# A change to a kernel

A Trainium2 kernel in Tile for eight cores. Each change is traced through the code before it is run; then its result is given, and at the end why.

## The inputs

From the reference program:

~~~python
D_MODEL = 1024
BATCH = 1
SEQ = 1024
DEPTH = 1
N_META = 16
BLOCK_Q = 128
EPS = 1e-6
NEG_INF = -1e30
SSM_WIDTH = D_MODEL // 2
SSM_GROUP = 16
SSM_GROUPS = SSM_WIDTH // SSM_GROUP
SSM_STATE = 64
DT_MIN = 1e-3
DT_MAX = 1e-1
ATT_HEADS = 4
QK_DIM = 64
V_DIM = 2 * QK_DIM
ATT_WIDTH = ATT_HEADS * V_DIM
QK_COLS = ATT_HEADS * 2 * QK_DIM
IN_COLS = SSM_WIDTH + 2 * QK_COLS + ATT_WIDTH + 2 * D_MODEL
SPLITS = (SSM_WIDTH,
          SSM_WIDTH + QK_COLS,
          SSM_WIDTH + 2 * QK_COLS,
          SSM_WIDTH + 2 * QK_COLS + ATT_WIDTH,
          SSM_WIDTH + 2 * QK_COLS + ATT_WIDTH + D_MODEL)
D_FF = ((8 * D_MODEL // 3 + 127) // 128) * 128
CONV_W = 3
kernel_name = 'hybrid_s5_diffattn_convffn_block'
~~~

## The kernel

This version passes the check below. Parts that the changes do not touch are left out, as marked.

~~~python
import math
from contextlib import ExitStack
import concourse.bass as bass
from concourse import mybir
BF = mybir.dt.bfloat16
F32 = mybir.dt.float32
HF = mybir.dt.float16
AF = mybir.ActivationFunctionType
ALU = mybir.AluOpType
AX = mybir.AxisListType
ALL = ("core_a", "core_b", "hbm")
GROUPS = [list(range(8))]
EPS = 1e-6
# ... lines 14 to 26 left out
def bc(ap, axis, n):
    a = ap.unsqueeze(axis)
    shape = list(a.shape)
    shape[axis] = n
    return a.broadcast_to(shape)
def kernel(tc, ins, outs):
    nc = tc.nc
    ET = mybir.EngineType
    region = ExitStack()
    region.enter_context(tc.manual_schedule(engines={ET.Activation, ET.SP, ET.Pool, ET.DVE, ET.PE}))
    out = outs[0]
    V, S, G, T = nc.vector, nc.scalar, nc.gpsimd, nc.tensor
    sy = nc.sync
    ds = bass.ds
    SET_EXP = "natural_log_exp_and_others"
    SET_GELU = "gelu_apprx_tanh_and_others"
    x = ins["x"][0]
    meta = ins["meta_tokens"]
    w_in = ins["w_in"][0]
    st = ExitStack()
    const = st.enter_context(tc.tile_pool(name="const", bufs=1))
    wp = st.enter_context(tc.tile_pool(name="wp", bufs=1))
    early = ExitStack()
    e1 = early.enter_context(tc.tile_pool(name="early1", bufs=1))
    mid = ExitStack()
    ep = mid.enter_context(tc.tile_pool(name="mid", bufs=1, side="right"))
    ek = mid.enter_context(tc.tile_pool(name="midk", bufs=2, side="right"))
    ident = const.tile([128, 128], BF, name="ident")
    identh = const.tile([128, 128], HF, name="identh")
    ones_bf = const.tile([128, 128], BF, name="ones_bf")
    pA = const.tile([128, 8], F32, name="pA")
    pB = const.tile([128, 8], F32, name="pB")
    pD = const.tile([128, 10], F32, name="pD")
# ... lines 60 to 65 stand in the diff
    xown_m = const.tile([64, 2, 1024], BF, name="xown_m")
    xown_h = const.tile([2, 1024], BF, name="xown_h")
    hown = const.tile([128, 8, 2, 65], HF, name="hown")
    sigs = const.tile([128, 8, 130], HF, name="sigs")
    siga = const.tile([128, 8, 130], HF, name="siga")
    ysend = const.tile([128, 8, 2, 65], BF, name="ysend")
    yrecv = const.tile([128, 8, 2, 65], BF, name="yrecv")
    asend8 = const.tile([128, 8, 65], BF, name="asend8")
    arecv = const.tile([128, 8, 65], BF, name="arecv")
    KB = 1024
    rec = wp.tile([128, 8, 1024], HF, name="rec", offset=20 * KB)
# ... lines 77 to 81 left out
    wst = e1.tile([128, 8, 384], BF, name="wst")
    wqkvh = e1.tile([128, 8, 448], HF, name="wqkvh")
# ... lines 84 to 89 left out
    hnT = e1.tile([128, 8, 1040], HF, name="hnT")
    wu = e1.tile([128, 8, 64], BF, name="wu")
    w_g = e1.tile([128, 8, 2048], BF, name="w_g")
    Wt = e1.tile([128, 4, 28, 16], BF, name="Wt")
    TB = e1.tile([128, 4, 2, 8, 16], BF, name="TB")
    pa = e1.tile([128, 28, 16], F32, name="pa")
    pb = e1.tile([128, 28, 16], F32, name="pb")
    pag = [e1.tile([128, 8, 16], F32, name="pag%d" % i) for i in range(2)]
# ... lines 98 to 101 left out
    prD = ep.tile([10, 128], BF, name="prD")
# ... lines 103 to 106 left out
    crow = ep.tile([64, 2, 2, 64], BF, name="crow")
    S.dma_start(out=prA[:], in_=ins["norm1_g"][0].rearrange("(m p) -> m p", p=128))
    pid = nc.partition_id()
    par = pid % 2
    opar = 1 - par
# ... lines 112 to 115 left out
    G.affine_select(out=ident[:], in_=ident[:], compare_op=ALU.not_equal, fill=1.0, base=0,
                    pattern=[[-1, 128]], channel_multiplier=1)
# ... lines 118 to 148 left out
    wk = w_in.rearrange("(k p) n -> p k n", p=128)
    sy.dma_start(out=xb[:], in_=xv[ds(pid // 4, 1), ds(pid % 4, 1)].rearrange("a b n d -> (a b n) d"))
    for t in range(3):
        sy.dma_start(out=wst[:, :, 128 * t:128 * t + 128], in_=wk[:, :, ds(512 + 512 * t + head * 128, 128)])
    for o in range(2):
        sy.dma_start(out=xm[8 * o:8 * o + 8, :], in_=mv[ds(par if o == 0 else opar, 1)][0])
    sy.dma_start(out=wu[:], in_=wk[:, :, ds(pid * 64, 64)])
    for h2 in range(2):
        sy.dma_start(out=bre[64 * h2:64 * h2 + 64], in_=ins["ssm_b_re"][0].rearrange("g s c -> s g c"))
        sy.dma_start(out=bim[64 * h2:64 * h2 + 64], in_=ins["ssm_b_im"][0].rearrange("g s c -> s g c"))
    sy.dma_start(out=crow[:, 0], in_=bc(ins["ssm_c_re"][0].rearrange("g c s -> (g c) s"), 1, 2))
    sy.dma_start(out=crow[:, 1], in_=bc(ins["ssm_c_im"][0].rearrange("g c s -> (g c) s"), 1, 2))
    sy.dma_start(out=prC[0:66, :], in_=ins["conv_w"][0].rearrange("j (m p) -> (j m) p", p=128))
    sy.dma_start(out=prC[66:88, :], in_=ins["conv_b"][0].rearrange("(m p) -> m p", p=128))
    sy.dma_start(out=prC[88:96, :], in_=ins["norm2_g"][0].rearrange("(m p) -> m p", p=128))
    sy.dma_start(out=prC[96:100, :], in_=ins["ssm_glu_b"][0].rearrange("(m p) -> m p", p=128))
    sy.dma_start(out=prC[100:101, :], in_=ins["subln_g"][:, :])
    xs = x.rearrange("(s two) d -> two s d", two=2)
    for a in range(2):
        sy.dma_start(out=xown_m[:, a, :], in_=xs[a, ds(pid * 64, 64)])
    sy.dma_start(out=hal_d[0, :, :], in_=meta[14:16, :])
# ... lines 170 to 175 stand in the diff
    V.tensor_copy(identh[:], ident[:])
    c01 = ep.tile([128, 2], F32, name="c01")
    V.memset(c01[:, 0:1], 0.0)
    V.memset(c01[:, 1:2], 1.0)
    V.tensor_copy(pf[:], c01[:, ds(par, 1)])
    opf = ep.tile([128, 1], F32, name="opf")
    V.tensor_scalar(opf[:], pf[:], -1.0, 1.0, op0=ALU.mult, op1=ALU.add)
# ... lines 183 to 186 left out
    V.tensor_copy(sl[:], slp[:, ds(head, 1)])
# ... lines 188 to 191 left out
    V.tensor_scalar(posB[:, 0:4], bc(nn[:, 0], 1, 4), pf[:], None, op0=ALU.add)
    V.tensor_scalar(posB[:, 4:8], bc(nn[:, 0], 1, 4), opf[:], None, op0=ALU.add)
    V.tensor_scalar(ind[:], nn[:], 15.0, None, op0=ALU.is_gt)
    V.tensor_scalar(tmp1[:], pf[:], -2.0, -15.0, op0=ALU.mult, op1=ALU.add)
# ... lines 196 to 199 left out
    masks = ep.tile([128, 2, 128], BF, name="masks")
# ... lines 201 to 212 left out
    pp = ps1.enter_context(tc.psum_pool(name="pp1", bufs=2))
    def ptile(pool, shape, dt, tag, bufs=None):
        return pool.tile(shape, dt, name=tag, tag=tag, **({"bufs": bufs} if bufs else {}))
    n1g = pA[:]
    n2g = pC[:, 88:96]
    glub = pC[:, 96:100]
    are = pB[:, 0:4]
    aim = pB[:, 4:8]
    dcol = pD[:, 0:4]
    kT = ep.tile([68, 2, 1040], HF, name="kT")
    qT = ep.tile([68, 2, 520], HF, name="qT")
    vt = ep.tile([128, 9, 192], BF, name="vt")
    hmeta = ep.tile([128, 8, 16], HF, name="hmeta")
    NP = lambda b: 16 if b == 8 else 128
    col0 = lambda b: (b // 4) * 520 + 8 + 128 * (b % 4)
    state = {}
    def norm(src, P, i):
        ss = ek.tile([128, 1], F32, name="ss")
        rr = ek.tile([128, 1], F32, name="rr")
        S.activation(sqj[:P, :], src[:P, :], AF.Square, accum_out=ss[:P, :])
        S.activation(rr[:P, :], ss[:P, :], AF.Ln, scale=1.0 / 1024, bias=epst[:P, :])
# ... lines 234 to 240 stand in the diff
    def fetch(b):
        R = (par if b < 4 else opar) * 4 + b % 4
        src = rec[:, ds(R, 1), :].rearrange("p a (k t) -> p (a k) t", k=8)
        return V.tensor_copy(hnT[:, :, col0(b):col0(b) + 128], src)
    def project(b):
# ... lines 246 to 252 stand in the diff
        state[b] = (P, n0, own, qps)
    def qk_norm(bs):
        P = NP(bs[0])
        nz = 4 if len(bs) == 1 else 6
        sq2 = scr[:, 0:384].rearrange("p (a d) -> p a d", a=6)
        s4 = ek.tile([128, 6], F32, name="s4")
        spans = []
        for b, o in zip(bs, (0, 4)):
            _, n0, own, qps = state[b]
            n = 4 - n0
            qv = qps[:, 0:256].rearrange("p (a d) -> p a d", a=4)
            spans.append((b, n0, o, n, qps, qv))
            S.activation(sq2[:P, o:o + n], qv[:P, n0:4], AF.Square)
        V.tensor_reduce(s4[:P, 0:nz], sq2[:P, 0:nz], axis=AX.X, op=ALU.add)
        for b, n0, o, n, qps, qv in spans:
            S.copy(vt[:P, b, :], qps[:P, 256:448])
        S.activation(s4[:P, 0:nz], s4[:P, 0:nz], AF.Ln, scale=1.0 / 64, bias=epst[:P, :])
        S.activation(s4[:P, 0:nz], s4[:P, 0:nz], AF.Exp, scale=-0.5)
        for b, n0, o, n, qps, qv in spans:
            V.tensor_tensor(qk_ext[:P, b, n0:4, 0:64], qv[:P, n0:4], bc(s4[:P, o:o + n], 2, 64), op=ALU.mult)
        tq = ptile(pp, [68, 6, 128], HF, "tq", 2)
        for b, n0, o, n, qps, qv in spans:
# ... lines 275 to 278 left out
    def qk_out(bs):
# ... lines 280 to 284 left out
        else:
            c0 = col0(bs[0])
            V.tensor_scalar(qT[:, :, c0:c0 + 128], tq[:, 0:2, :], gqk[:], None, op0=ALU.mult)
            V.tensor_copy(kvo[:, :, :, c0:c0 + 128], tq[:, 2:6, :].rearrange("p (o j) s -> p o j s", o=2))
    tp = norm(xb, 128, 0)
# ... lines 290 to 303 left out
    G.tensor_tensor(wqkvh[:, :, 384:448], wu[:], bc(n1g, 2, 64), op=ALU.mult)
# ... lines 305 to 311 left out
    Sel = ep.tile([128, 4, 224], BF, name="Sel")
    G.memset(Sel[:], 0.0)
    for m in range(4):
        G.tensor_copy(Sel[:, m, 96:128], ident[:, m:128:4])
    G.tensor_copy(E_sw[:], IJ[:, ds(par, 1), :].squeeze(1))
    def outer2(dst, e0, a0, e1_, a1, n, sub, e, A, B):
# ... lines 318 to 323 stand in the diff
    dt_ = ep.tile([128, 4], F32, name="dt_")
    adt = ep.tile([128, 4], F32, name="adt")
    th = ep.tile([128, 4], F32, name="th")
    rnd = ep.tile([128, 4], F32, name="rnd")
    th8 = ep.tile([128, 4], F32, name="th8")
    mag = ep.tile([128, 4, 44], F32, name="mag")
# ... lines 330 to 332 left out
    rot = ep.tile([128, 2, 4, 130], F32, name="rot", tag="rot")
    rotC, rotS = rot[:, 0], rot[:, 1]
    scr3 = scr[:].rearrange("p (g e) -> p g e", g=4)
    def fold(k):
        if k in (2, 5):
            S.activation(wqkvh[:, k, 0:384], wst[:, k, :], AF.Copy, scale=n1g[:, k:k + 1])
        else:
            V.tensor_scalar(wqkvh[:, k, 0:384], wst[:, k, :], n1g[:, k:k + 1], None, op0=ALU.mult)
    S.activation(dt_[:], ldt[:], AF.Exp)
# ... lines 342 to 355 left out
    for g in range(2):
        V.tensor_scalar(Pt[:, g, :], EX[:], th[:, g:g + 1], ph0[:], op0=ALU.mult, op1=ALU.add)
    V.tensor_scalar(rnd[:], th8[:], MAGIC, MAGIC, op0=ALU.add, op1=ALU.subtract)
    for g in range(2, 4):
        V.tensor_scalar(Pt[:, g, :], EX[:], th[:, g:g + 1], ph0[:], op0=ALU.mult, op1=ALU.add)
    V.tensor_tensor(th8[:], th8[:], rnd[:], op=ALU.subtract)
    V.tensor_scalar(sc44, Pt[:], MAGIC, MAGIC, op0=ALU.add, op1=ALU.subtract)
# ... lines 363 to 366 left out
    tp = norm(xm, 16, 1)
    for g in range(4):
        V.tensor_scalar(rotS[:, g, :], nvec[:], th8[:, g:g + 1], None, op0=ALU.mult)
    V.tensor_scalar(scr3, rotS, MAGIC, MAGIC, op0=ALU.add, op1=ALU.subtract)
    V.tensor_copy(hmeta[:], tp[:, :, 0:16])
    V.tensor_tensor(rotS, rotS, scr3, op=ALU.subtract)
    V.tensor_copy(hnT[:].rearrange("p k (o s) -> p k o s", o=2)[:, :, :, 0:8],
                  tp[:, :, 0:16].rearrange("p k (o s) -> p k o s", o=2))
    V.scalar_tensor_tensor(rotC, in0=rotS, scalar=-1.0, in1=rotS, op0=ALU.mult, op1=ALU.max)
# ... lines 376 to 411 stand in the diff
    G.tensor_scalar(lbr[64:128, :], Qt[64:128, :, 36], -1.0, None, op0=ALU.add)
    G.tensor_scalar(lbi[0:64, :], Qt[0:64, :, 36], -1.0, None, op0=ALU.mult)
    G.tensor_copy(lbi[64:128, :], Pt[64:128, :, 36])
    G.tensor_tensor(f_r[:], lbr[:], are, op=ALU.mult)
    G.tensor_tensor(t4[:], lbi[:], aim, op=ALU.mult)
    G.tensor_tensor(f_r[:], f_r[:], t4[:], op=ALU.add)
    G.tensor_tensor(f_r[:], f_r[:], den[:], op=ALU.mult)
    G.tensor_tensor(f_i[:], lbi[:], are, op=ALU.mult)
    G.tensor_tensor(t4[:], lbr[:], aim, op=ALU.mult)
    G.tensor_tensor(f_i[:], f_i[:], t4[:], op=ALU.subtract)
    G.tensor_tensor(f_i[:], f_i[:], den[:], op=ALU.mult)
    G.tensor_tensor(bbr[:], bre[:], bc(f_r[:], 2, 16), op=ALU.mult)
    G.tensor_tensor(t64[:], bim[:], bc(f_i[:], 2, 16), op=ALU.mult)
    G.tensor_tensor(bbr[:], bbr[:], t64[:], op=ALU.subtract)
    G.tensor_tensor(bbi[:], bim[:], bc(f_r[:], 2, 16), op=ALU.mult)
    G.tensor_tensor(t64[:], bre[:], bc(f_i[:], 2, 16), op=ALU.mult)
    G.tensor_tensor(bbi[:], bbi[:], t64[:], op=ALU.add)
    G.tensor_scalar(crs[:], c_r[:], sgn[:], None, op0=ALU.mult)
    G.tensor_scalar(cis[:], c_i[:], sgn[:], None, op0=ALU.mult)
    G.tensor_copy(CC[0:64], c_r[0:64])
    G.tensor_scalar(CC[64:128], c_i[64:128], -1.0, None, op0=ALU.mult)
    G.tensor_tensor(Pm[:], Pt[:, :, 0:28], bc(dmask[:], 1, 4), op=ALU.mult)
    G.tensor_tensor(Qm[:], Qt[:, :, 0:28], bc(dmask[:], 1, 4), op=ALU.mult)
    for g in range(4):
        PB, QB = Pt[:, g, 28:36], Qt[:, g, 28:36]
        outer2(TB[:, g, 0], PB, bbr[:, g], QB, bbi[:, g], 8, False, G, *pag)
        outer2(TB[:, g, 1], PB, bbi[:, g], QB, bbr[:, g], 8, True, G, *pag)
    for g in range(4):
# ... lines 440 to 450 stand in the diff
    qk_norm((1, 5))
    project(2)
    project(6)
    qk_out((0, 4))
    fetch(3)
    fetch(7)
    qk_norm((2, 6))
    project(3)
    project(7)
    qk_out((1, 5))
    lamp = ep.tile([64, 2], F32, name="lamp")
    V.tensor_tensor(lamp[:], pD[0:64, 6:10:2], pD[0:64, 7:10:2], op=ALU.mult)
    ones_f = ep.tile([64, 128], F32, name="ones_f")
    V.memset(ones_f[:], 1.0)
    lps = ptile(pp, [128, 2], F32, "w", 1)
    T.matmul(lps[:], lhsT=ones_f[:], rhs=lamp[:], start=True, stop=True)
    lame = ep.tile([128, 2], F32, name="lame")
    S.activation(lame[:], lps[:], AF.Exp)
    V.tensor_tensor(nlam[:], lame[:, 1:2], lame[:, 0:1], op=ALU.subtract)
    V.tensor_scalar(nlam[:], nlam[:], -(0.8 - 0.6), None, op0=ALU.add)
    tpc_ = ptile(pp, [128, 102], BF, "w", 1)
    T.transpose(tpc_[:, 0:101], prC[:], ident[0:101, 0:101])
# ... lines 473 to 513 stand in the diff
        u_m = ep.tile([2, 4, 8, 16], BF, name="u_m")
        ups = w_([128, 8, 64], F32)
        for o in range(2):
            for m in range(4):
                for i in range(4):
                    T.matmul(ups[:, m * 2 + o, :], lhsT=Sel[:, m, 96 - 32 * i:224 - 32 * i],
                             rhs=vt[:, 4 * o + i, 128:192], start=(i == 0), stop=(i == 3))
        S.copy(u_sb[:].rearrange("p g t c -> p t g c"), ups[:].rearrange("p t (g c) -> p t g c", g=4))
        upm = w_([2, 8, 64], F32)
        for o in range(2):
            for m in range(4):
# ... lines 525 to 530 stand in the diff
            T.transpose(tu[:, g, 2:130], u_sb[:, g].rearrange("p t c -> p (t c)"), ident[:])
        V.tensor_copy(U[:], tu[:, :, 0:130])
    BT = ep.tile([128, 4, 2, 128], BF, name="BT")
    Mt = ep.tile([128, 4, 128], BF, name="Mt")
    zt = ep.tile([128, 4, 130], F32, name="zt")
    zs = ep.tile([128, 4, 130], F32, name="zs", tag="zy")
    Rt = ep.tile([128, 4, 130], F32, name="Rt")
    V1 = ep.tile([128, 4, 131], BF, name="V1")
    V2 = ep.tile([128, 4, 131], BF, name="V2")
    def ssm2():
        tpb = w_([128, 8, 128], BF)
        for g in range(4):
            for z in range(2):
                T.transpose(tpb[:, 2 * g + z, :], TB[:, g, z].rearrange("p a b -> p (a b)"), ident[:])
        S.copy(BT[:].rearrange("p g z s -> p (g z) s"), tpb[:])
        for gg in range(2):
            xp = w_([128, 2, 130], F32)
            xw = w_([128, 2, 130], F32)
            for g2 in range(2):
                g = 2 * gg + g2
                T.matmul(xp[:, g2, :], lhsT=BT[:, g, 0, :], rhs=U[:, g, :], start=True, stop=True)
                T.matmul(xw[:, g2, :], lhsT=BT[:, g, 1, :], rhs=U[:, g, :], start=True, stop=True)
# ... lines 553 to 559 stand in the diff
            for a in range(2):
                for m in range(4):
# ... lines 562 to 611 stand in the diff
    def att_meta():
        msf = ptile(p2, [128, 5, 2, 16], F32, "g", 1)
        for i in range(-1, 4):
            M = 8 if i < 0 else 128
            q0 = 0 if i < 0 else 8 + 128 * i
            for j in range(2):
                T.matmul(msf[:M, i + 1, j, :], lhsT=qT[:, j, q0:q0 + M], rhs=kv[:, j, :, 0:8], start=True, stop=(i >= 0))
                if i < 0:
                    T.matmul(msf[:M, 0, j, :], lhsT=ident[:M, :M], rhs=masks[:M, :, 0:8], start=False, stop=True)
        V.tensor_copy(msS[0:8, 0], msf[0:8, 0])
# ... lines 622 to 694 stand in the diff
        T.transpose(to[:, :M], on[:M, :], ident[:M, :M])
        if i < 0:
            V.tensor_scalar(asend8[:, 0, 0:1], to[:, 7:8], sub02[:], None, op0=ALU.mult)
        else:
            V.tensor_scalar(asend8[:, 2 * i:2 * i + 2, 1:65], to[:].rearrange("p (r s) -> p r s", r=2), sub02[:], None,
                            op0=ALU.mult)
# ... lines 701 to 729 stand in the diff
    late = ExitStack()
    lp = late.enter_context(tc.tile_pool(name="late", bufs=1, reuse_waits="tile"))
    lr = late.enter_context(tc.tile_pool(name="lateR", bufs=1, side="right", reuse_waits="tile"))
    ps4 = ExitStack()
    p4 = ps4.enter_context(tc.psum_pool(name="pp4", bufs=5, reuse_waits="tile"))
    p4d = ps4.enter_context(tc.psum_pool(name="pp4d", bufs=3, reuse_waits="tile"))
    w_up = []
    for c in range(11):
        t = lp.tile([128, 8, 2, 256], BF, name="w_up%d" % c, offset=8 * KB * c)
        for z in range(2):
            sy.dma_start(out=t[:, :, z, :], in_=wup[:, :, z, 256 * c:256 * c + 256])
        w_up.append(t)
    wdv = ins["w_down"][0].rearrange("(k p) n -> p k n", p=128)
    w_dn = []
    for c in range(2):
        t = lr.tile([128, 22, 512], BF, name="w_dn%d" % c)
        sy.dma_start(out=t[:], in_=wdv[:, :, 512 * c:512 * c + 512])
        w_dn.append(t)
# ... lines 748 to 755 left out
    r2 = lp.tile([128, 130], F32, name="r2", offset=B0 + 12000)
    hb = lp.tile([128, 4], F32, name="hb", offset=B0 + 12544)
    fin = lp.tile([128, 1024], BF, name="fin", offset=B0 + 12576)
    lk = lambda shape, dt, name, off, sz: [lp.tile(shape, dt, name="%s%d" % (name, i), offset=B0 + off + sz * i)
                                           for i in range(3)]
    am_ = lk([128, 3, 130], BF, "am", 12576, 800)
    sgt_ = lk([128, 130], BF, "sgt", 15040, 288)
# ... lines 763 to 769 stand in the diff
        V.tensor_scalar(dst[:], dst[:], 0.5, 0.5, op0=ALU.mult, op1=ALU.add)
    yv = yrecv[:].rearrange("p (t z) a s -> p t z (a s)", z=2)
    V.tensor_tensor(y512[:], yv[:, :, 0, :], yv[:, :, 1, :], op=ALU.add)
    for m in range(4):
        zp = ptile(p4, [128, 130], F32, "a")
        for k in range(4):
            T.matmul(zp[:], lhsT=w_glu[:, k, 128 * m:128 * m + 128], rhs=y512[:, k, :], start=(k == 0), stop=(k == 3))
        sgt = sgt_[m % 2]
# ... lines 778 to 784 stand in the diff
        for m in range(a, b):
            for k in range(4):
                T.matmul(so[:, m - a, :], lhsT=w_so[:, k, 128 * m:128 * m + 128], rhs=y2[:, k, :], start=(k == 0), stop=(k == 3))
        V.tensor_tensor(mix[:, a:b, :], so[:, 0:n, :], sigs[:, a:b, :], op=ALU.mult)
    for t, (a, b) in enumerate(trip):
        n = b - a
        ao = ptile(p4, [128, 3, 130], F32, "a")
# ... lines 792 to 796 left out
        V.tensor_tensor(am[:, 0:n, :], ao[:, 0:n, :], siga[:, a:b, :], op=ALU.mult)
        V.tensor_tensor(mix[:, a:b, :], mix[:, a:b, :], am[:, 0:n, :], op=ALU.add)
    for (a, b) in trip:
        n = b - a
        op_ = ptile(p4, [128, 3, 130], F32, "a")
        for m in range(a, b):
            o2 = op_[:, m - a, :].rearrange("p (a s) -> p a s", a=2)
            f = slice(128 * m, 128 * m + 128)
            for k in range(8):
                T.matmul(op_[:, m - a, :], lhsT=w_o[:, k, f], rhs=mix[:, k, :], start=(k == 0), stop=False)
            for z in range(2):
                T.matmul(o2[:, z, 1:65], lhsT=xown_m[:, z, f], rhs=ident[0:64, 0:64], start=False, stop=False)
            T.matmul(o2[:, :, 0], lhsT=xown_h[:, f], rhs=ident[0:2, 0:2], start=False, stop=True)
        V.tensor_copy(h2T[:, a:b, :].rearrange("p m (s a) -> p m a s", a=2),
                      op_[:, 0:n, :].rearrange("p m (a s) -> p m a s", a=2))
        S.activation(h2s[:, a:b, :], h2T[:, a:b, :], AF.Square)
# ... lines 813 to 821 stand in the diff
    ups = {}
    def ffn_up(m):
        wt = w_up[m // 2]
        c0 = (m % 2) * 128
        ap_ = ptile(p4, [128, 2, 130], F32, "a")
        for z in range(2):
            for k in range(8):
                T.matmul(ap_[:, z, :], lhsT=wt[:, k, z, c0:c0 + 128], rhs=h2g[:, k, :], start=(k == 0), stop=(k == 7))
        cv = cv_[m % 3]
        S.activation(cv[:], ap_[:, 0, 2:130], AF.Identity, scale=cw(2, m), bias=pC[:, 66 + m:67 + m])
        V.scalar_tensor_tensor(cv[:], in0=ap_[:, 0, 1:129], scalar=cw(1, m), in1=cv[:], op0=ALU.mult, op1=ALU.add)
        V.scalar_tensor_tensor(cv[:], in0=ap_[:, 0, 0:128], scalar=cw(0, m), in1=cv[:], op0=ALU.mult, op1=ALU.add)
        ups[m] = (ap_, cv)
    def ffn_act(m):
        ap_, cv = ups[m]
        gl = gl_[m % 3]
        S.activation(gl[:], cv[:], AF.Gelu_apprx_tanh)
# ... lines 839 to 845 left out
    for c, (c0, n) in enumerate(((0, 512), (512, 256), (768, 256))):
        dp = ptile(p4d, [128, 512], F32, "d")
        for m in range(n // 128):
            f = c0 // 128 + m
            T.matmul(dp[:, 128 * m:128 * m + 128], lhsT=h2T[:, f, 2:130], rhs=ident[:], start=(m == 0), stop=False,
                     skip_group_check=True)
# ... lines 852 to 856 left out
        with tc.collective(replica_groups=GROUPS, shared_outs=[ev], sems=1, stream="out%d" % c) as cc:
            (sem,) = cc.sems
            inc = cc.remote_dma_broadcast_einops(ev, fin[:, c0:c0 + n], remote_sem=sem, repeat="R p f -> S p R f")
            cc.wait_inc(sem, inc, acquire=[ev])
        sy.dma_start(out=ov[:, :, c0:c0 + n], in_=ev)
# ... lines 862 to 865 left out
~~~

## The check

Each version is built for the chip and then run in the instruction-level simulator with its race detector on. The run must end, and the outputs must be finite and agree with the reference within bounds. A version can fail by a data race, a semaphore race, a deadlock, NaN or inf, wrong values, a read of memory that it has not written, or a refusal by the build. The simulator fills memory that was never written with NaN and refuses most reads of bytes that still belong to an earlier tile. Tile gives a tile its slot at its first write; tiles of one tag take their slots in the order in which the code first writes them, while other ready work may be reordered; a deadlock over slots is found when the kernel is built.

## Change 1, to the kernel above

~~~diff
--- before.py
+++ after.py
@@ -60,6 +60,7 @@
     pC = const.tile([128, 101], F32, name="pC")
     pf = const.tile([128, 1], F32, name="pf")
     epst = const.tile([128, 1], F32, name="epst")
+    mhalf = const.tile([128, 1], F32, name="mhalf")
     sub02 = const.tile([128, 1], F32, name="sub02")
     gqk = const.tile([68, 1], F32, name="gqk")
     nlam = const.tile([128, 1], F32, name="nlam")
@@ -170,6 +171,7 @@
     sy.dma_start(out=hal_d[1:8, :, :], in_=x[0:896, :].rearrange("(r t) d -> r t d", t=128)[:, 126:128, :])
     wup = ins["w_up"][0].rearrange("(k p) (z n) -> p k z n", p=128, z=2)
     V.memset(epst[:], EPS)
+    V.memset(mhalf[:], -0.5)
     hpi = ep.tile([128, 1], F32, name="hpi")
     V.memset(hpi[:], TWO_PI / 4)
     V.memset(ones_bf[:], 1.0)
@@ -234,7 +236,7 @@
         S.activation(rr[:P, :], rr[:P, :], AF.Exp, scale=-0.5)
         xn = xns[i]
         V.tensor_scalar(xn[:P, :], src[:P, :], rr[:P, :], None, op0=ALU.mult)
-        tp = ptile(pp, [128, 8, 128], HF, "tp", 1)
+        tp = ptile(pp, [128, 8, 128], HF, "mm", 5)
         for k in range(8):
             T.transpose(tp[:, k, :P], xn[:P, 128 * k:128 * k + 128], identh[:P, :P])
         return tp
@@ -246,7 +248,7 @@
         P = NP(b)
         own = b < 4 or b == 8
         f0, n0 = (0, 0) if own else (128, 2)
-        qps = ptile(pp, [128, 448], F32, "mm", 4)
+        qps = ptile(pp, [128, 448], F32, "mm", 5)
         for k in range(8):
             l = hmeta[:, k, :] if b == 8 else hnT[:, k, col0(b):col0(b) + 128]
             T.matmul(qps[:P, f0:448], lhsT=l, rhs=wqkvh[:, k, f0:448], start=(k == 0), stop=(k == 7))
@@ -318,6 +320,17 @@
         e.tensor_tensor(A[:, 0:n, :], bc(e0, 2, 16), bc(a0, 1, n), op=ALU.mult)
         e.tensor_tensor(B[:, 0:n, :], bc(e1_, 2, 16), bc(a1, 1, n), op=ALU.mult)
         e.tensor_tensor(dst, A[:, 0:n, :], B[:, 0:n, :], op=ALU.subtract if sub else ALU.add)
+    small = lambda n: ep.tile([128, 4], F32, name=n)
+    lbr, lbi, den, f_r, f_i, t4 = [small(n) for n in ("lbr", "lbi", "den", "f_r", "f_i", "t4")]
+    med = lambda n, dt=F32: ep.tile([128, 4, 16], dt, name=n)
+    bbr, bbi, t64, crs, cis = [med(n) for n in ("bbr", "bbi", "t64", "crs", "cis")]
+    CC = med("CC", BF)
+    CT = ep.tile([128, 2, 4, 8, 16], BF, name="CT")
+    Pm = ep.tile([128, 4, 28], F32, name="Pm")
+    Qm = ep.tile([128, 4, 28], F32, name="Qm")
+    c_r = ep.tile([128, 4, 16], F32, name="c_r")
+    c_i = ep.tile([128, 4, 16], F32, name="c_i")
+    V.memset(gqk[64:68, :], 1.0)
     tpb_ = ptile(pp, [128, 8], BF, "w", 1)
     T.transpose(tpb_[:], prB[:], ident[0:8, 0:8])
     V.tensor_copy(pB[:], tpb_[:])
@@ -376,36 +389,34 @@
     for t, z, b in ((Pt, TWO_PI, 0.0), (Qt, -TWO_PI, hpi[:]), (rotS, TWO_PI, 0.0), (rotC, -TWO_PI, hpi[:])):
         S.activation(t[:], t[:], AF.Sin, scale=z, bias=b)
     S.preload_act_table_set(SET_EXP)
+    warm = ptile(pp, [128, 512], F32, "mm", 5)
+    for _ in range(12):
+        T.matmul(warm[:, 0:384], lhsT=ident[:], rhs=wst[:, 0, :], start=True, stop=True)
+    tpd = ptile(pp, [128, 144], BF, "w", 1)
+    T.transpose(tpd[:, 0:10], prD[:], ident[0:10, 0:10])
+    for z in range(2):
+        T.transpose(tpd[:, 16 + 64 * z:80 + 64 * z], crow[:, z].rearrange("p a b -> p (a b)"), ident[0:64, 0:64])
     project(8)
     first = fetch(0)
     project(0)
     fetch(4)
     project(4)
     fetch(1)
-    tpd_ = ptile(pp, [128, 10], BF, "w", 1)
-    T.transpose(tpd_[:], prD[:], ident[0:10, 0:10])
-    V.tensor_copy(pD[:], tpd_[:])
-    V.memset(gqk[:], 1.0)
-    V.tensor_tensor(gqk[0:64, :], pD[0:64, 4:5], pD[0:64, 5:6], op=ALU.mult)
-    V.tensor_scalar(gqk[0:64, :], gqk[0:64, :], 0.125, None, op0=ALU.mult)
-    c_r = ep.tile([128, 4, 16], F32, name="c_r")
-    c_i = ep.tile([128, 4, 16], F32, name="c_i")
-    for z, dst in ((0, c_r), (1, c_i)):
-        tpc = ptile(pp, [128, 64], BF, "w", 1)
-        T.transpose(tpc[:], crow[:, z].rearrange("p a b -> p (a b)"), ident[0:64, 0:64])
-        V.tensor_copy(dst[:].rearrange("p g c -> p (g c)"), tpc[:])
-    small = lambda n: ep.tile([128, 4], F32, name=n)
-    lbr, lbi, den, f_r, f_i, t4 = [small(n) for n in ("lbr", "lbi", "den", "f_r", "f_i", "t4")]
-    med = lambda n, dt=F32: ep.tile([128, 4, 16], dt, name=n)
-    bbr, bbi, t64, crs, cis = [med(n) for n in ("bbr", "bbi", "t64", "crs", "cis")]
-    CC = med("CC", BF)
-    CT = ep.tile([128, 2, 4, 8, 16], BF, name="CT")
-    Pm = ep.tile([128, 4, 28], F32, name="Pm")
-    Qm = ep.tile([128, 4, 28], F32, name="Qm")
+    for t in range(4):
+        d = sy.dma_start(out=w_g[:, :, 512 * t:512 * t + 512], in_=wk[:, :, 2048 + 512 * t:2560 + 512 * t])
+        if t == 0:
+            tc.add_manual_dep(d.ins, first.ins.name,
+                              mybir.DependencyInfo(mybir.DependencyClass.Sync, mybir.DependencyReason.DATA),
+                              reason="loads behind the gather")
+    V.tensor_copy(pD[:], tpd[:, 0:10])
     V.tensor_tensor(den[:], are, are, op=ALU.mult)
     V.tensor_tensor(t4[:], aim, aim, op=ALU.mult)
+    V.tensor_copy(c_r[:].rearrange("p g c -> p (g c)"), tpd[:, 16:80])
     V.tensor_tensor(den[:], den[:], t4[:], op=ALU.add)
+    V.tensor_tensor(gqk[0:64, :], pD[0:64, 4:5], pD[0:64, 5:6], op=ALU.mult)
+    V.tensor_copy(c_i[:].rearrange("p g c -> p (g c)"), tpd[:, 80:144])
     V.reciprocal(den[:], den[:])
+    V.tensor_scalar(gqk[0:64, :], gqk[0:64, :], 0.125, None, op0=ALU.mult)
     G.tensor_tensor(Pt[:], Pt[:], mag[:], op=ALU.mult)
     G.tensor_tensor(Qt[:], Qt[:], mag[:], op=ALU.mult)
     G.tensor_scalar(lbr[0:64, :], Pt[0:64, :, 36], -1.0, None, op0=ALU.add)
@@ -440,11 +451,11 @@
         PC, QC = Pt[:, g, 36:44], Qt[:, g, 36:44]
         outer2(CT[:, 0, g], PC, crs[:, g], QC, cis[:, g], 8, False, G, *pag)
         outer2(CT[:, 1, g], QC, crs[:, g], PC, cis[:, g], 8, True, G, *pag)
+    project(1)
     qk_norm((8,))
-    project(1)
     fetch(5)
+    project(5)
     qk_norm((0, 4))
-    project(5)
     qk_out((8,))
     fetch(2)
     fetch(6)
@@ -473,41 +484,36 @@
     V.tensor_copy(pC[:], tpc_[:, 0:101])
     V.tensor_scalar(masks[:, 1, :], dif[:], -1e30, None, op0=ALU.mult)
     V.tensor_scalar(sub02[:], pC[:, 100:101], 1.0 - (0.8 - 0.6), None, op0=ALU.mult)
+    hv = hown[:].rearrange("p k a s -> p k (a s)")
+    for a in range(2):
+        off = (par if a == 0 else opar) * 520 + (7 + pid * 64)
+        V.tensor_tensor(hown[:, :, a, :], hnT[:, :, ds(off, 65)], bc(n1g, 2, 65), op=ALU.mult)
+    trip = [(0, 3), (3, 6), (6, 8)]
+    def gate(z, t):
+        a, b = trip[t]
+        dst = (sigs, siga)[z]
+        gp = ptile(*gpool)
+        for m in range(a, b):
+            for k in range(8):
+                c0 = z * 1024 + m * 128
+                T.matmul(gp[:, m - a, :], lhsT=w_g[:, k, c0:c0 + 128], rhs=hv[:, k, :], start=(k == 0), stop=(k == 7))
+        S.copy(dst[:, a:b, :], gp[:, 0:b - a, :])
+    gpool = (pp, [128, 3, 130], F32, "w", 1)
     qk_norm((3, 7))
     qk_out((2, 6))
+    gate(0, 0)
     qk_out((3, 7))
-    for t in range(4):
-        d = sy.dma_start(out=w_g[:, :, 512 * t:512 * t + 512], in_=wk[:, :, 2048 + 512 * t:2560 + 512 * t])
-        if t == 0:
-            tc.add_manual_dep(d.ins, first.ins.name,
-                              mybir.DependencyInfo(mybir.DependencyClass.Sync, mybir.DependencyReason.DATA),
-                              reason="loads behind the gather")
     sy.dma_start(out=w_glu[:], in_=ins["ssm_glu_w"][0].rearrange("(k p) n -> p k n", p=128))
     sy.dma_start(out=w_so[:], in_=ins["w_ssm_out"][0].rearrange("(k p) n -> p k n", p=128))
     sy.dma_start(out=w_ao[:], in_=ins["w_att_out"][0].rearrange("(k p) n -> p k n", p=128))
     sy.dma_start(out=w_o[:], in_=ins["w_o"][0].rearrange("(k p) n -> p k n", p=128))
     sy.dma_start(out=xown_h[:], in_=hal_d[ds(pid, 1), :, :].squeeze(0))
     ps1.close()
-    region.close()
-    region.enter_context(tc.manual_schedule(engines={ET.Activation, ET.SP}))
     ps2 = ExitStack()
     p2 = ps2.enter_context(tc.psum_pool(name="pp2", bufs=1, reuse_waits="tile"))
     w_ = lambda shape, dt: ptile(p2, shape, dt, "w", 3)
     kv = kT[:].rearrange("p j (o s) -> p j o s", o=2)
-    for a in range(2):
-        off = (par if a == 0 else opar) * 520 + (7 + pid * 64)
-        V.tensor_tensor(hown[:, :, a, :], hnT[:, :, ds(off, 65)], bc(n1g, 2, 65), op=ALU.mult)
-    hv = hown[:].rearrange("p k a s -> p k (a s)")
-    trip = [(0, 3), (3, 6), (6, 8)]
-    def gate(z, t):
-        a, b = trip[t]
-        dst = (sigs, siga)[z]
-        gp = ptile(p2, [128, 3, 130], F32, "g", 1)
-        for m in range(a, b):
-            for k in range(8):
-                c0 = z * 1024 + m * 128
-                T.matmul(gp[:, m - a, :], lhsT=w_g[:, k, c0:c0 + 128], rhs=hv[:, k, :], start=(k == 0), stop=(k == 7))
-        S.copy(dst[:, a:b, :], gp[:, 0:b - a, :])
+    gpool = (p2, [128, 3, 130], F32, "g", 1)
     U = ep.tile([128, 4, 130], BF, name="U")
     def ssm1():
         u_sb = ep.tile([128, 4, 8, 16], BF, name="u_sb", tag="uy")
@@ -525,6 +531,8 @@
                 T.matmul(upm[:, m * 2 + o, :], lhsT=ident[0:16, 8 * o + m:8 * o + m + 5:4], rhs=vt[0:16, 8, 128:192],
                          start=True, stop=True)
         S.copy(u_m[:].rearrange("p g t c -> p t g c"), upm[:].rearrange("p t (g c) -> p t g c", g=4))
+        return u_sb, u_m
+    def ssm1b(u_sb, u_m):
         tu = w_([128, 4, 132], BF)
         for g in range(4):
             T.transpose(tu[:, g, 0:2], u_m[:, g].rearrange("p t c -> p (t c)"), ident[0:2, 0:2])
@@ -553,7 +561,15 @@
             sl2 = slice(2 * gg, 2 * gg + 2)
             V.tensor_tensor(zt[:, sl2], xp[:], rotC[:, sl2], op=ALU.mult)
             V.tensor_tensor(zs[:, sl2], xw[:], rotS[:, sl2], op=ALU.mult)
-        G.tensor_tensor(zt[:], zt[:], zs[:], op=ALU.add)
+            V.tensor_tensor(zt[:, sl2], zt[:, sl2], zs[:, sl2], op=ALU.add)
+        for g in range(4):
+            V.tensor_tensor_scan(Rt[:, g, :], mag[:, g, 43:44].broadcast_to([128, 130]), zt[:, g, :], 0.0,
+                                 ALU.mult, ALU.add)
+        G.memset(V1[:, :, 0:1], 0.0)
+        G.memset(V2[:, :, 0:1], 0.0)
+        G.tensor_tensor(V1[:, :, 1:131], Rt[:], rotC[:], op=ALU.mult)
+        V.tensor_tensor(V2[:, :, 1:131], Rt[:], rotS[:], op=ALU.mult)
+    def ssm2b():
         Wv = Wt[:].rearrange("p g (a i o) c -> p g a (i o c)", a=2, o=2)
         mps = w_([128, 4, 128], F32)
         for g in range(4):
@@ -562,50 +578,39 @@
                     c0 = (2 * m + a) * 16
                     T.matmul(mps[:, g, c0:c0 + 16], lhsT=Wv[:, g, a, 32 * (3 - m):32 * (7 - m)], rhs=CC[:, g, :],
                              start=True, stop=True)
+        for g in range(4):
             V.scalar_tensor_tensor(Mt[:, g, :], in0=E_sw[:], scalar=dcol[:, g:g + 1], in1=mps[:, g, :],
                                    op0=ALU.mult, op1=ALU.add)
-        for g in range(4):
-            V.tensor_tensor_scan(Rt[:, g, :], mag[:, g, 43:44].broadcast_to([128, 130]), zt[:, g, :], 0.0,
-                                 ALU.mult, ALU.add)
-        G.memset(V1[:, :, 0:1], 0.0)
-        G.memset(V2[:, :, 0:1], 0.0)
-        G.tensor_tensor(V1[:, :, 1:131], Rt[:], rotC[:], op=ALU.mult)
-        V.tensor_tensor(V2[:, :, 1:131], Rt[:], rotS[:], op=ALU.mult)
+    def wt(g, e, A, B):
+        outer2(Wt[:, g], Pm[:, g], bbr[:, g], Qm[:, g], bbi[:, g], 28, False, e, A, B)
     def a2a(recv_t, send_t, stream):
         with tc.collective(replica_groups=GROUPS, shared_outs=[recv_t], sems=1, stream=stream) as cc:
             (sem,) = cc.sems
             inc = cc.remote_dma_broadcast_einops(recv_t, send_t, remote_sem=sem, rearrange="R P S F -> S P R F")
             cc.wait_inc(sem, inc, acquire=[recv_t])
-    def ssm3():
-        ypad = ep.tile([65, 2, 8, 2, 64], BF, name="ypad", tag="rot")
-        yg = ep.tile([65, 2, 8, 64], BF, name="yg", tag="uy")
-        yTt = ep.tile([128, 2, 520], BF, name="yTt", tag="zy")
-        ypss = []
-        for hf in range(2):
-            yps = w_([65, 4, 128], F32)
-            for g in range(4):
-                c = slice(65 * hf, 65 * hf + 65)
-                T.matmul(yps[:, g, :], lhsT=U[:, g, c], rhs=Mt[:, g, :], start=True, stop=False)
-                T.matmul(yps[:, g, :], lhsT=V1[:, g, c], rhs=CT[:, 0, g].rearrange("p t c -> p (t c)"), start=False, stop=False)
-                T.matmul(yps[:, g, :], lhsT=V2[:, g, c], rhs=CT[:, 1, g].rearrange("p t c -> p (t c)"), start=False, stop=True)
-            ypss.append(yps)
-        S.preload_act_table_set(SET_GELU)
-        for hf in range(2):
-            S.activation(yg[:, hf].rearrange("p t (g c) -> p g t c", g=4),
-                         ypss[hf][:].rearrange("p g (t c) -> p g t c", t=8), AF.Gelu_apprx_tanh)
-        S.preload_act_table_set(SET_EXP)
-        V.tensor_scalar(ypad[:, :, :, 0, :], yg[:], opf[0:65, :], None, op0=ALU.mult)
-        G.tensor_scalar(ypad[:, :, :, 1, :], yg[:], pf[0:65, :], None, op0=ALU.mult)
-        for a in range(2):
-            ty = w_([128, 4, 2, 66], BF)
-            for m in range(4):
-                for hf in range(2):
-                    T.transpose(ty[:, m, hf, 0:65], ypad[:, hf, m * 2 + a].rearrange("p a b -> p (a b)"),
-                                ident[0:65, 0:65])
-            V.tensor_copy(yTt[:, a].rearrange("p (h n m) -> p m h n", m=4, h=2), ty[:, :, :, 0:65])
-            G.tensor_copy(ysend[:, :, a, 1:65], yTt[:, a, 8:520].rearrange("p (r s) -> p r s", r=8))
-            G.tensor_copy(ysend[:, :, a, 0:1], yTt[:, a, 7:456:64].unsqueeze(2))
-        a2a(yrecv[:].rearrange("p r a s -> p r (a s)"), ysend[:].rearrange("p r a s -> p r (a s)"), "ssm")
+    ypad = ep.tile([65, 2, 8, 2, 64], BF, name="ypad", tag="rot")
+    yg = ep.tile([65, 2, 8, 64], BF, name="yg", tag="uy")
+    yTt = ep.tile([128, 2, 520], BF, name="yTt", tag="zy")
+    def ssm3a(hf):
+        yps = w_([65, 4, 128], F32)
+        for g in range(4):
+            c = slice(65 * hf, 65 * hf + 65)
+            T.matmul(yps[:, g, :], lhsT=U[:, g, c], rhs=Mt[:, g, :], start=True, stop=False)
+            T.matmul(yps[:, g, :], lhsT=V1[:, g, c], rhs=CT[:, 0, g].rearrange("p t c -> p (t c)"), start=False, stop=False)
+            T.matmul(yps[:, g, :], lhsT=V2[:, g, c], rhs=CT[:, 1, g].rearrange("p t c -> p (t c)"), start=False, stop=True)
+        S.activation(yg[:, hf].rearrange("p t (g c) -> p g t c", g=4),
+                     yps[:].rearrange("p g (t c) -> p g t c", t=8), AF.Gelu_apprx_tanh)
+        V.tensor_scalar(ypad[:, hf, :, 0, :], yg[:, hf], opf[0:65, :], None, op0=ALU.mult)
+        V.tensor_scalar(ypad[:, hf, :, 1, :], yg[:, hf], pf[0:65, :], None, op0=ALU.mult)
+    def ssm3b(a):
+        ty = w_([128, 4, 2, 66], BF)
+        for m in range(4):
+            for hf in range(2):
+                T.transpose(ty[:, m, hf, 0:65], ypad[:, hf, m * 2 + a].rearrange("p a b -> p (a b)"),
+                            ident[0:65, 0:65])
+        V.tensor_copy(yTt[:, a].rearrange("p (h n m) -> p m h n", m=4, h=2), ty[:, :, :, 0:65])
+        G.tensor_copy(ysend[:, :, a, 1:65], yTt[:, a, 8:520].rearrange("p (r s) -> p r s", r=8))
+        G.tensor_copy(ysend[:, :, a, 0:1], yTt[:, a, 7:456:64].unsqueeze(2))
     stt = {}
     msS = ep.tile([128, 5, 2, 16], F32, name="msS")
     mxm = ep.tile([128, 5, 2], F32, name="mxm")
@@ -622,73 +627,93 @@
         V.tensor_copy(msS[:, 1:5], msf[:, 1:5])
         V.tensor_reduce(mxm[0:8, 0, :], msS[0:8, 0], axis=AX.X, op=ALU.max, negate=True)
         V.tensor_reduce(mxm[:, 1:5, :], msS[:, 1:5], axis=AX.X, op=ALU.max, negate=True)
-    def att_scores(i):
-        M = 8 if i < 0 else 128
-        q0 = 0 if i < 0 else 8 + 128 * i
-        nb = i + 1
-        W = 128 * nb
-        mx = ek.tile([128, 2], F32, name="mx") if nb else mxm[:, 0, :]
-        ls = ek.tile([128, 2, 2], F32, name="ls")
-        pm = ek.tile([128, 2, 16], BF, name="pm")
-        msf = msS[:, i + 1]
-        ptj = []
-        for j in range(2):
-            if nb:
-                sp = ptile(p2, [128, 2, 512], F32, "sp", 2)
-                for o in range(2):
-                    T.matmul(sp[:, o, 0:W], lhsT=qT[:, j, q0:q0 + M], rhs=kv[:, j, o, 8:8 + W], start=True, stop=False,
-                             skip_group_check=True)
-                    T.matmul(sp[:, o, W - 128:W], lhsT=ident[:], rhs=masks[:, o, :], start=False, stop=True,
-                             skip_group_check=True)
-                V.tensor_reduce(mx[:, j:j + 1], sp[:, :, 0:W], axis=AX.XY, op=ALU.max, negate=True)
-                V.tensor_tensor(mx[:, j:j + 1], mx[:, j:j + 1], mxm[:, i + 1, j:j + 1], op=ALU.min)
-                pt = ek.tile([128, 2, 512], BF, name="pt%d" % j, bufs=2)
-                S.activation(pt[:, :, 0:W], sp[:, :, 0:W], AF.Exp, bias=mx[:M, j:j + 1], accum_out=ls[:M, 0, j:j + 1])
-                ptj.append(pt)
-            S.activation(pm[:M, j, :], msf[:M, j, :], AF.Exp, bias=mx[:M, j:j + 1], accum_out=ls[:M, 1, j:j + 1])
+    tile_m = lambda i: 8 if i < 0 else 128
+    def sc(i, j):
+        if i not in stt:
+            stt[i] = {"sp": {}, "pt": {}, "mx": ek.tile([128, 2], F32, name="mx"),
+                      "ls": ek.tile([128, 2, 2], F32, name="ls"), "pm": ek.tile([128, 2, 16], BF, name="pm")}
+        if i < 0:
+            return
+        q0 = 8 + 128 * i
+        W = 128 * (i + 1)
+        sp = ptile(p2, [128, 2, 512], F32, "sp", 2)
+        for o in range(2):
+            T.matmul(sp[:, o, 0:W], lhsT=qT[:, j, q0:q0 + 128], rhs=kv[:, j, o, 8:8 + W], start=True, stop=False,
+                     skip_group_check=True)
+            T.matmul(sp[:, o, W - 128:W], lhsT=ident[:], rhs=masks[:, o, :], start=False, stop=True,
+                     skip_group_check=True)
+        stt[i]["sp"][j] = sp
+    def rmax(i, j):
+        d = stt[i]
+        mx, W = d["mx"], 128 * (i + 1)
+        V.tensor_reduce(mx[:, j:j + 1], d["sp"][j][:, :, 0:W], axis=AX.XY, op=ALU.max, negate=True)
+        V.tensor_tensor(mx[:, j:j + 1], mx[:, j:j + 1], mxm[:, i + 1, j:j + 1], op=ALU.min)
+    def expo(i, j):
+        d = stt[i]
+        M = tile_m(i)
+        ls, pm = d["ls"], d["pm"]
+        b = mxm[:M, 0, j:j + 1] if i < 0 else d["mx"][:, j:j + 1]
+        if i >= 0:
+            W = 128 * (i + 1)
+            pt = ek.tile([128, 2, 512], BF, name="pt%d" % j, bufs=2)
+            S.activation(pt[:, :, 0:W], d["sp"][j][:, :, 0:W], AF.Exp, bias=b, accum_out=ls[:, 0, j:j + 1])
+            d["pt"][j] = pt
+        S.activation(pm[:M, j, :], msS[:M, i + 1, j, :], AF.Exp, bias=b, accum_out=ls[:M, 1, j:j + 1])
+    def diag(i):
+        d = stt[i]
+        M = tile_m(i)
+        ls = d["ls"]
         rl = ek.tile([128, 2], F32, name="rl")
-        if nb:
+        dg = ek.tile([128, 2, 128], BF, name="dg")
+        if i >= 0:
             V.tensor_tensor(rl[:M, :], ls[:M, 0, :], ls[:M, 1, :], op=ALU.add)
             V.reciprocal(rl[:M, :], rl[:M, :])
         else:
             V.reciprocal(rl[:M, :], ls[:M, 1, :])
-        V.tensor_tensor(rl[:M, 1:2], rl[:M, 1:2], nlam[:M, :], op=ALU.mult)
-        dg = ek.tile([128, 2, 128], BF, name="dg")
+        V.tensor_scalar(dg[:M, 0, :M], ident[:M, :M], rl[:M, 0:1], None, op0=ALU.mult)
+        V.tensor_scalar(dg[:M, 1, :M], ident[:M, :M], rl[:M, 1:2], nlam[:M, :], op0=ALU.mult, op1=ALU.mult)
+        d["dg"] = dg
+    def trans(i, e0=None):
+        d = stt[i]
+        M = tile_m(i)
+        nb = i + 1
+        dg = d["dg"]
+        wTm = ek.tile([16, 128], BF, name="wTm")
+        wT = ek.tile([128, 2, 4, 128], BF, name="wT")
+        d["wT"] = (wTm, wT)
+        for o in range(2 if nb else 0):
+            tw = w_([128, 4, 128], F32)
+            for b in range(nb):
+                for j in range(2):
+                    T.matmul(tw[:, b, :], lhsT=d["pt"][j][:, o, 128 * b:128 * b + 128], rhs=dg[:, j, :],
+                             start=(j == 0), stop=(j == 1))
+            if o == 0:
+                S.copy(wT[:, o, 0:nb, :], tw[:, 0:nb, :])
+            else:
+                V.tensor_copy(wT[:, o, 0:nb, :], tw[:, 0:nb, :])
+        b2 = w_([128, 128], F32)
         for j in range(2):
-            V.tensor_scalar(dg[:M, j, :M], ident[:M, :M], rl[:M, j:j + 1], None, op0=ALU.mult)
-        stt[i] = (ptj, pm, dg)
-    def att_out(i):
-        M = 8 if i < 0 else 128
+            T.matmul(b2[0:16, :M], lhsT=d["pm"][:M, j, :], rhs=dg[:M, j, :M], start=(j == 0), stop=(j == 1))
+        V.tensor_copy(wTm[:, :M], b2[0:16, :M])
+    def pv(i):
+        d = stt[i]
+        M = tile_m(i)
         nb = i + 1
-        ptj, pm, dg = stt[i]
-        b2 = w_([128, 128], F32)
-        wTm = ek.tile([16, 128], BF, name="wTm")
-        for j in range(2):
-            T.matmul(b2[0:16, :M], lhsT=pm[:M, j, :], rhs=dg[:M, j, :M], start=(j == 0), stop=(j == 1))
-        V.tensor_copy(wTm[:, :M], b2[0:16, :M])
-        wT = ek.tile([128, 2, 4, 128], BF, name="wT")
-        if nb:
-            for o in range(2):
-                tw = w_([128, 4, 128], F32)
-                for b in range(nb):
-                    for j in range(2):
-                        T.matmul(tw[:, b, :], lhsT=ptj[j][:, o, 128 * b:128 * b + 128], rhs=dg[:, j, :],
-                                 start=(j == 0), stop=(j == 1))
-                if o == 0:
-                    S.copy(wT[:, o, 0:nb, :], tw[:, 0:nb, :])
-                else:
-                    V.tensor_copy(wT[:, o, 0:nb, :], tw[:, 0:nb, :])
+        wTm, wT = d["wT"]
         ops = w_([128, 128], F32)
-        T.matmul(ops[:M, :], lhsT=wTm[:, :M], rhs=vt[0:16, 8, 0:128], start=True, stop=(nb == 0))
         for o in range(2):
             for b in range(nb):
-                T.matmul(ops[:], lhsT=wT[:, o, b, :], rhs=vt[:, o * 4 + b, 0:128], start=False,
-                         stop=(o == 1 and b == nb - 1))
+                T.matmul(ops[:], lhsT=wT[:, o, b, :], rhs=vt[:, o * 4 + b, 0:128], start=(o == 0 and b == 0), stop=False)
+        T.matmul(ops[:M, :], lhsT=wTm[:, :M], rhs=vt[0:16, 8, 0:128], start=(nb == 0), stop=True)
         osq = ek.tile([128, 128], F32, name="osq")
         oss = ek.tile([128, 1], F32, name="oss")
         S.activation(osq[:M, :], ops[:M, :], AF.Square, accum_out=oss[:M, :])
-        S.activation(oss[:M, :], oss[:M, :], AF.Ln, scale=1.0 / 128, bias=epst[:M, :])
-        S.activation(oss[:M, :], oss[:M, :], AF.Exp, scale=-0.5)
+        G.tensor_scalar(oss[:M, :], oss[:M, :], 1.0 / 128, EPS, op0=ALU.mult, op1=ALU.add)
+        G.tensor_tensor(oss[:M, :], oss[:M, :], mhalf[:M, :], op=ALU.pow)
+        d["o"] = (ops, oss)
+    def fin_att(i):
+        M = tile_m(i)
+        ops, oss = stt[i]["o"]
         on = ek.tile([128, 128], BF, name="on")
         V.tensor_scalar(on[:M, :], ops[:M, :], oss[:M, :], None, op0=ALU.mult)
         to = w_([128, 128], BF)
@@ -701,29 +726,77 @@
             n = 2 if i < 3 else 1
             V.tensor_scalar(asend8[:, 2 * i + 1:2 * i + 1 + n, 0:1],
                             to[:, 63:64 * n:64].unsqueeze(2), sub02[:], None, op0=ALU.mult)
+    for e in range(0, 28, 7):
+        outer2(Wt[:, 3, e:e + 7], Pm[:, 3, e:e + 7], bbr[:, 3], Qm[:, 3, e:e + 7], bbi[:, 3], 7, False, G, *pag)
     att_meta()
-    att_scores(-1)
-    att_scores(0)
-    ssm1()
-    gate(0, 0)
+    sc(0, 0)
+    sc(0, 1)
+    rmax(0, 0)
+    expo(0, 0)
+    rmax(0, 1)
+    expo(0, 1)
+    sc(-1, 0)
+    expo(-1, 0)
+    expo(-1, 1)
+    u2 = ssm1()
+    sc(1, 0)
+    rmax(1, 0)
+    expo(1, 0)
+    diag(0)
+    diag(-1)
+    sc(1, 1)
+    rmax(1, 1)
+    trans(0)
+    trans(-1)
+    expo(1, 1)
+    ssm1b(*u2)
     gate(0, 1)
-    for g in range(4):
-        outer2(Wt[:, g], Pm[:, g], bbr[:, g], Qm[:, g], bbi[:, g], 28, False, V, pa, pb)
+    pv(0)
+    pv(-1)
+    sc(2, 0)
+    rmax(2, 0)
+    expo(2, 0)
+    diag(1)
+    sc(2, 1)
+    rmax(2, 1)
+    fin_att(0)
+    fin_att(-1)
+    trans(1)
+    expo(2, 1)
+    gate(0, 2)
     ssm2()
-    att_out(-1)
-    gate(0, 2)
-    att_scores(1)
+    pv(1)
+    sc(3, 0)
+    rmax(3, 0)
+    expo(3, 0)
+    diag(2)
+    sc(3, 1)
+    rmax(3, 1)
+    fin_att(1)
+    trans(2)
+    expo(3, 1)
     gate(1, 0)
-    att_out(0)
+    wt(0, V, pa, pb)
+    wt(1, V, pa, pb)
+    pv(2)
+    S.preload_act_table_set(SET_GELU)
+    diag(3)
+    trans(3)
+    fin_att(2)
+    wt(2, V, pa, pb)
     gate(1, 1)
-    att_scores(2)
+    pv(3)
+    ssm2b()
+    fin_att(3)
+    ssm3a(0)
+    ssm3a(1)
     gate(1, 2)
-    ssm3()
-    att_out(1)
-    att_scores(3)
-    att_out(2)
-    att_out(3)
+    ssm3b(0)
+    ssm3b(1)
+    a2a(yrecv[:].rearrange("p r a s -> p r (a s)"), ysend[:].rearrange("p r a s -> p r (a s)"), "ssm")
     a2a(arecv[:], asend8[:], "att")
+    region.close()
+    region.enter_context(tc.manual_schedule(engines={ET.Activation, ET.SP}))
     ps2.close()
     mid.close()
     early.close()
@@ -763,7 +836,6 @@
     cv_ = lk([128, 128], F32, "cv", 12576 + 2048, 512)
     gl_ = lk([128, 128], BF, "gl", 12576 + 2048 + 1536, 256)
     every = lp.tile([128, 8, 1024], BF, name="every", offset=0)
-    S.preload_act_table_set(SET_GELU)
     V.tensor_scalar(hb[:], glub, 0.5, None, op0=ALU.mult)
     for dst in (sigs, siga):
         S.activation(dst[:], dst[:], AF.Tanh, scale=0.5)
@@ -778,7 +850,6 @@
         S.activation(sgt[:], zp[:], AF.Tanh, scale=0.5, bias=hb[:, m:m + 1])
         V.tensor_scalar(sgt[:], sgt[:], 0.5, 0.5, op0=ALU.mult, op1=ALU.add)
         V.tensor_tensor(y2[:, m, :], y512[:, m, :], sgt[:], op=ALU.mult)
-    S.preload_act_table_set(SET_EXP)
     for (a, b) in trip:
         n = b - a
         so = ptile(p4, [128, 3, 130], F32, "a")
@@ -813,9 +884,8 @@
     nps = ptile(p4, [128, 130], F32, "a")
     for k in range(8):
         T.matmul(nps[:], lhsT=ones_bf[:], rhs=h2s[:, k, :], start=(k == 0), stop=(k == 7))
-    S.activation(r2[:], nps[:], AF.Ln, scale=1.0 / 1024, bias=epst[:])
-    S.activation(r2[:], r2[:], AF.Exp, scale=-0.5)
-    S.preload_act_table_set(SET_GELU)
+    V.tensor_scalar(r2[:], nps[:], 1.0 / 1024, EPS, op0=ALU.mult, op1=ALU.add)
+    G.tensor_tensor(r2[:], r2[:], mhalf[:].broadcast_to([128, 130]), op=ALU.pow)
     V.tensor_tensor(h2g[:], h2T[:], bc(n2g, 2, 130), op=ALU.mult)
     V.tensor_tensor(h2g[:], h2g[:], bc(r2[:], 1, 8), op=ALU.mult)
     cw = lambda j, m: pC[:, 22 * j + m:22 * j + m + 1]
~~~

### Trace

1. The diff, hunk by hunk.
   - `mhalf` [128,1] F32 joins `const`, memset to -0.5.
   - `norm`'s `tp` moves to tag `"mm"`; that tag goes from 4 slots to 5.
   - The `lbr`…`c_i` tiles and a memset of `gqk[64:68]` move up.
   - New `warm` matmuls; one `tpd` tile replaces `tpd_`/`tpc`; the `w_g` loads move up.
   - `project(1)` and `project(5)` go ahead of a `qk_norm`.
   - `hown` and `gate(0, 0)` run in pool `pp`, tag `"w"`; the five-engine manual region now lasts until both `a2a` calls.
   - SSM and attention are split into pieces and interleaved (tags `w` 3, `g` 1, `sp` 2, `ek` 2).
   - Table preloads move; Ln/Exp become `ALU.pow` on Pool.

2. PSUM totals. `pp` has `mm` 5, `w` 1, `tq` 2. A `tp` of 8·128 fp16 is 2048 bytes, a `qps` is 448·4 = 1792, and `tq` is 6·128·2 = 1536: one bank each, 8 in all. `p2` has `w` 3, `g` 1 and `sp` 2·(2·512·4 = 4096 B, two banks) = 4, so 8. The Trainium skill gives 8 banks of 2 KiB. Both fit.

3. Does the 5-slot `mm` ring stall with the projections moved forward? First writes run tp0, tp1, warm, qps8, qps0, qps4, qps1, qps5. qps4 takes tp0's slot and qps1 takes tp1's, whose printed readers are the `hmeta`/`hnT` copies; qps5 takes warm's. At `project(5)` at most 8, 0, 4, 1 and 5 are live, which is five. `project(2)` follows the readers of 0 and 4. The operand of `project(1)` comes from `fetch(1)` and that of `project(5)` from `fetch(5)`, both earlier. No stall.

4. New tiles in the front part. `warm` reads `ident` and `wst[:, 0, :]` (384 columns, all three loads) and has no reader. `tpd` receives columns 0:10, 16:80 and 80:144; its V copies read exactly those. `gqk[64:68]` is set by memset and `gqk[0:64]` by the product, so all 68 rows are written before `qk_out` reads them. `den` and `t4` have their tiles above their use.

5. Is `hown` read too early? Its dynamic slice reaches at most 520+7+448+65 = 1040, the width of `hnT`. `fetch(3)` and `fetch(7)` are issued before `qk_norm((2, 6))`, the meta columns before that, and all are on V ahead of the new lines. `gate(0, 0)` uses `gpool`, set before its first call; its `w` slot follows `tpc_`, read by the `pC` copy. `w_g` is loaded behind `first`, which is `fetch(0)`, already defined. The read is covered.

6. In-order queues now hold ACT, DVE, Pool and PE through attention. Could a slot wait form a cycle? `ls` has 2 slots: `expo(0,0)` takes one, `expo(-1,0)` the second, so `expo(1,0)` needs `ls(0)` released by `diag(0)`, which is later in the code. `diag(0)` is on V behind `rmax(1,0)` only, and reads `ls(0)` that is already complete. It needs nothing from `expo(1,0)`, so ACT waits and then proceeds.

7. `pm` is tighter: `expo(1,0)` writes a third `pm`, and `pm(0)` is last read by the b2 matmuls of `trans(0)`. PE reaches them after `sc(1,1)`, tw0 and tw1. `sc(1,1)` takes `sp(0,1)`, freed by `expo(0,1)`. Slots of `w`: ups A, upm B, tw0 C, tw1 A, b2 B; A and B are freed by ACT copies in `ssm1()`, issued before `expo(1,0)`. So b2 does not need `S.copy(wT...)`, which sits behind the stalled ACT instruction. `dg(0)` and `dg(-1)` fill free slots. The b2 of `trans(-1)` may take C, but only after b2(0) has freed ACT. No cycle.

8. Middle and last trips. `expo(2,0)` needs `pt0(0)`, `ls(-1)` and `pm(-1)`, read in `trans(0)`, `diag(-1)` and `trans(-1)`, all earlier. `expo(3,0)` needs those of tile 1, read in `diag(1)`/`trans(1)`, earlier. `dg(1)` waits for `trans(0)`. For `trans(3)`, `ops(2)` is still held until `fin_att(2)`: tw0 and tw1 take the other two slots and b2 takes tw0's, freed by `S.copy`, whose ACT predecessors are the Square of `pv(2)` and the preload. V then does tw1, b2 and `fin_att(2)`. `ops(0)` and `ops(-1)` leave one slot for `to(0)`. `mps` is freed by the `Mt` lines before `fin_att(3)`. Each closes.

9. Untouched bytes. `mx` and `wT` for i = -1 are never written or read; `expo` uses `mxm[:M, 0, ...]` and `pv` loops over nb = 0. `ls(-1)` is read only at `[:M, 1, :]`, which `expo(-1, j)` writes for j = 0 and 1. `pv` starts its group at o = 0, b = 0, or at the `wTm` matmul when nb = 0, and ends on `wTm` with stop. Sums are the same set of terms.

10. Tags `rot`, `uy`, `zy`. The tile() calls for `ypad`, `yg` and `yTt` now come early, but slots go at first write: `u_sb` is written in `ssm1` and `yg` in `ssm3a`; `rot` is last read for `V1`/`V2` and `ypad` written later; `zs` is consumed before `yTt`. The `zt` add on V sits inside the gg loop after both of its inputs.

11. `Wt`: g = 3 comes in four 7-row pieces on Pool with `pag` (8 rows, enough for 7), g = 0, 1, 2 on V with `pa`/`pb`. All four precede `ssm2b`, which alone reads `Wt`. `Mt` is made from one `mps` after all its matmuls, and `ssm3a` comes after.

12. Operands of the pow. `oss`, `r2` and `mhalf` are in SBUF, and PSUM `nps` is read by V, so Pool touches no PSUM. Base values are sums of squares scaled plus EPS, hence positive; exponent -0.5 matches the old exp(-0.5·ln). The Trainium skill does not say whether Pool takes pow; that is a residual doubt. The broadcast form also appears at `mag[:, g, 43:44].broadcast_to`.

13. Activation tables. The GELU preload follows the last attention Exp, `expo(3, 1)`. Later functions are Copy, Square, Gelu, Tanh and Identity; no Ln or Exp remains printed after it. Could a missing Square give wrong values? The Trainium skill says cheap functions fill every set and that a pass places needed loads, so no fault is shown.

14. Collectives. `ysend` is completed by `ssm3b(0)` and `ssm3b(1)`, `asend8` by all five `fin_att`. Every core sends "ssm", waits, then sends "att"; no core's "ssm" send depends on another's "att". The waits keep their `acquire`.

15. Weighing: the riskiest access is the third `pm` written by `expo(1,0)`, closed by `T.matmul(b2[0:16, :M], ...)`, which PE reaches without ACT. Remaining doubt lies in pow on Pool and in left-out lines. No fault follows from the printed lines, so a pass is forecast.

Verdict before the run: it passes the check (chance of passing: 77 in 100).

### Result

The version passed the check.

## Why change 1 passed

A near version read memory that it had not written, or went out of bounds:

~~~text
concourse.bass_interp.WorkerFailure: Worker process crashed during simulation: 1 (exit code 1), 2 (exit code 1), 3 (exit code 1), 4 (exit code 1), 5 (exit code 1), 6 (exit code 1), 7 (exit code 1), 8 (exit code 1)
Worker 1 raised RuntimeError: Attempt to read data for sbuf tensor w_g_149 (id: 44) accessed memory that's uninitialized
(The other workers' errors are in this exception's `raised`, and on stderr.)
~~~

From that version to this one:

~~~diff
--- before.py
+++ after.py
@@ -403,4 +403,10 @@
     project(4)
     fetch(1)
+    for t in range(4):
+        d = sy.dma_start(out=w_g[:, :, 512 * t:512 * t + 512], in_=wk[:, :, 2048 + 512 * t:2560 + 512 * t])
+        if t == 0:
+            tc.add_manual_dep(d.ins, first.ins.name,
+                              mybir.DependencyInfo(mybir.DependencyClass.Sync, mybir.DependencyReason.DATA),
+                              reason="loads behind the gather")
     V.tensor_copy(pD[:], tpd[:, 0:10])
     V.tensor_tensor(den[:], are, are, op=ALU.mult)
@@ -498,10 +504,4 @@
     gate(0, 0)
     qk_out((3, 7))
-    for t in range(4):
-        d = sy.dma_start(out=w_g[:, :, 512 * t:512 * t + 512], in_=wk[:, :, 2048 + 512 * t:2560 + 512 * t])
-        if t == 0:
-            tc.add_manual_dep(d.ins, first.ins.name,
-                              mybir.DependencyInfo(mybir.DependencyClass.Sync, mybir.DependencyReason.DATA),
-                              reason="loads behind the gather")
     sy.dma_start(out=w_glu[:], in_=ins["ssm_glu_w"][0].rearrange("(k p) n -> p k n", p=128))
     sy.dma_start(out=w_so[:], in_=ins["w_ssm_out"][0].rearrange("(k p) n -> p k n", p=128))
~~~

The place where this change could most easily have broken is the first gate. `gate(0, 0)` moves up into the `pp` section, and its `T.matmul(gp[:, m - a, :], lhsT=w_g[:, k, c0:c0 + 128], ...)` reads `w_g`. Tile makes a read wait only for writes that stand before it in the code. The line that keeps it right is `d = sy.dma_start(out=w_g[:, :, 512 * t:512 * t + 512], ...)`, which now stands after `fetch(1)`, well ahead of `gate(0, 0)`. The four loads fill columns 0 to 2047, and `gate(0, 0)` reads columns 0 to 383.

The near version differs only in having that loop after `gate(0, 0)` and `qk_out((3, 7))`. The gate's matmuls then had no earlier writer, and all eight workers crashed; the one error printed, worker 1's, reads `sbuf tensor w_g_149 ... accessed memory that's uninitialized`. The message names the tensor, not the reader; between the loop's two places `gate(0, 0)` is the only printed reader of `w_g`.

The rule, that bytes must be written by code earlier than their reader, follows from Tile's dependency tracking, and the message shows the effect. In the kernel before the change the loop stood before every gate call, which protected it. A chip run of either version is not run.

The trace in hindsight. The forecast was right. Step 5 decided it, but only in part: "`w_g` is loaded behind `first`" shows that the load follows the gather, and the step never says that the load loop stands before `gate(0, 0)`, which is what closes the read.

Step 14 is false in "Every core sends "ssm", waits, then sends "att"": `cc.wait_inc(sem, inc, acquire=[recv_t])` executes nothing and holds no engine; later accesses to `recv_t` wait.

Step 8 rests on `b2` taking any free `w` slot; the build settles that no slot cycle exists. The pass settles pow on Pool for the build and simulator, not for the chip. Steps 3 and 13 rest partly on left-out lines.

To carry over. When a consumer such as a matmul is moved earlier in a Tile kernel, check that the DMA writing each operand still stands before it in the code, since a load placed later gives the read nothing to wait for.
